# A change to a kernel

A Trainium2 kernel in raw Bass. Each change is traced through the code before it is run; then its result is given, and at the end why.

## The inputs

From the reference program:

~~~python
D_MODEL = 1024
BATCH = 1
SEQ = 512
DEPTH = 2
GRID_W = 64
MIX_WIDTH = 2 * D_MODEL
FOURIER_WIDTH = MIX_WIDTH // 2
N_FOURIER_GROUPS = 4
FOURIER_GROUP = FOURIER_WIDTH // N_FOURIER_GROUPS
ATTN_WIDTH = MIX_WIDTH - FOURIER_WIDTH
HEAD_DIM = 128
N_Q_HEADS = ATTN_WIDTH // HEAD_DIM
N_KV_HEADS = 2
Q_PER_KV = N_Q_HEADS // N_KV_HEADS
KV_WIDTH = N_KV_HEADS * HEAD_DIM
Q_BLOCK = 128
ROPE_THETA = 10000.0
ROPE_AXIS_DIM = HEAD_DIM // 2
RNN_WIDTH = MIX_WIDTH
N_RNN_BLOCKS = 16
RNN_BLOCK = RNN_WIDTH // N_RNN_BLOCKS
CONV_WIDTH = 4
CONV_LEFT = 2
RG_LRU_C = 8.0
NORM_EPS = 1e-6
EVEN_IN_WIDTH = 2 * FOURIER_WIDTH + ATTN_WIDTH + 2 * KV_WIDTH + ATTN_WIDTH
EVEN_SPLITS = (FOURIER_WIDTH,
               2 * FOURIER_WIDTH,
               2 * FOURIER_WIDTH + ATTN_WIDTH,
               2 * FOURIER_WIDTH + ATTN_WIDTH + KV_WIDTH,
               2 * FOURIER_WIDTH + ATTN_WIDTH + 2 * KV_WIDTH)
DEPTH_2 = 1
CHUNK = 64
EPS = 1e-6
GDN_HEADS = 8
GDN_DK = 128
def setup_inputs(seed=0):
    out = dict(first_inputs(seed))
    for name, value in second_inputs(seed + 1).items():
        if name != "x":
            out[name + "_2"] = value
    return out
def setup_inputs(seed=0):
    import zlib
    import numpy as np
    out = dict(_drawn_inputs(seed))
    spreads = {}
    factors = {'q_gain': 8.0,
     'k_gain': 4.675,
     'gate_a_b': 8.0,
     'gate_x_b': 5.785,
     'gdn_out_norm_w_2': 3.96,
     'hgrn_out_norm_w_2': 2.722,
     'norm_xattn_w_2': 5.196,
     'norm_mem_w_2': 5.15,
     'router_group_b_2': 64.0,
     'router_expert_b_2': 30.743,
     'final_norm_w_2': 7.628,
     'norm_ffn_w_2': 8.0}
    for name, (base, spread) in spreads.items():
        noise = np.random.default_rng([zlib.crc32(name.encode()), seed]).standard_normal(out[name].shape)
        drawn = base * np.exp(spread * noise) if base else spread * noise
        out[name] = jnp.asarray(drawn.astype(out[name].dtype))
    for name, factor in factors.items():
        out[name] = (out[name] * factor).astype(out[name].dtype)
    return out
~~~

## The kernel

This version passes the check below. Parts that the changes do not touch are left out, as marked.

~~~python
from contextlib import ExitStack
import numpy as np
import concourse.bass as bass
from concourse import mybir
F32 = mybir.dt.float32
F32R = mybir.dt.float32r
I32 = mybir.dt.int32
U32 = mybir.dt.uint32
ACT = mybir.ActivationFunctionType
ALU = mybir.AluOpType
AX = mybir.AxisListType
P = 128
SEQ = 512
NT = SEQ // P
D = 1024
KD = D // P
HD = 128
EPS = 1e-6
BIG = 1e30
GROUPS, GROUP = 4, 256
NQ, NKV = 8, 2
# ... lines 22 to 38 left out
def constants():
    out = {}
    c = np.arange(GROUP)
    ang = 2.0 * np.pi * ((c[:, None] * c[None, :]) % GROUP) / GROUP
# ... lines 43 to 51 stand in the diff
    col = (s % grid_w).astype(np.float32)[:, None] * inv[None, :]
    cos = np.concatenate([np.cos(row), np.cos(row), np.cos(col), np.cos(col)], 1)
    sin = np.concatenate([-np.sin(row), np.sin(row), -np.sin(col), np.sin(col)], 1)
    out["c_rope"] = np.stack([cos, sin]).astype(np.float32)
    i, j = np.arange(P)[:, None], np.arange(P)[None, :]
    same = lambda w: i // w == j // w
    masks = [
# ... lines 59 to 61 left out
        np.where(i <= j, 0.0, -BIG),
        np.where(i > j, 0.0, BIG),
# ... lines 64 to 69 left out
        np.ones((P, P)),
        np.broadcast_to(j, (P, P)),
# ... lines 72 to 76 left out
def build(nc, io):
    ctx = ExitStack()
    sems = {}
    REUSED = {
# ... lines 81 to 98 left out
        "xa_av": ("at_av", NQ),
        "xa_exp": ("at_exp", NQ * NT),
        "xa_pT": ("at_pT", NQ * NT),
        "xa_hi": ("at_hi", NQ),
# ... lines 103 to 129 stand in the diff
        "picked2": ("x_in1", 32),
        "picked3": ("x_in2", 32),
        "e_in4": ("x_in3", 48),
        "mem_in": ("gain_in", 32),
# ... lines 134 to 151 left out
    def after(name, n):
        return sem(name), (REUSED[name][1] + n if name in REUSED else n)
    def sem(name):
        if name in REUSED:
            name = REUSED[name][0]
        if name not in sems:
            sems[name] = ctx.enter_context(nc.semaphore(name))
        return sems[name]
# ... lines 160 to 174 left out
    def view(name, region, shape, dtype=F32, at=0):
        return nc.alloc_sbuf_tensor_at(name, shape, dtype, offset=regions + region * REG + at)
# ... lines 177 to 189 left out
    psum = [ctx.enter_context(nc.psum_tensor(f"bank{b}", [P, 512], F32)) for b in range(8)]
# ... lines 191 to 199 left out
    units, panels = [], []
# ... lines 201 to 209 left out
    def panel(srcs, evac, nj=4):
# ... lines 211 to 243 left out
    pn = {}
# ... lines 245 to 269 left out
    pn["xv"] = [panel(wcol(io["xattn_wkv_2"][0], D + c), "A", nj=MEM // P) for c in (0, 512)]
    pn["xq"] = [panel(wcol(io["xattn_wq_2"][0], c), "A") for c in (0, 512)]
    pn["xo"] = [panel(wcol(io["xattn_wo_2"][0], c), "D") for c in (0, 512)]
    resid = view("resid", 0, [P, NT, D])
    hT_hi, hT_lo = view("hT_hi", 1, [P, KD, SEQ], F32R), view("hT_lo", 2, [P, KD, SEQ], F32R)
    xs = view("xs", 3, [P, NT, D])
    prow = view("prow", 7, [P, 3, P], at=12288)
# ... lines 277 to 284 stand in the diff
    HC, HS = GROUP // 2, SEQ // 2
    ymixT = view("ymixT", 3, [P, KD, SEQ])
    fgate = view("fgate", 4, [P, KD, SEQ])
    mixf_hi, mixf_lo = view("mixf_hi", 5, [P, KD, SEQ], F32R), view("mixf_lo", 6, [P, KD, SEQ], F32R)
# ... lines 289 to 298 left out
    XC = 6
# ... lines 300 to 363 left out
    both = scratch("both", [P, NT, NE])
    before = scratch("before", [P, NT + 1, NE])
# ... lines 366 to 403 left out
    T0, T1, T2, T3 = 200, 232, 264, 296
    ABC, GG, BETA, NBETA, CUM, ECUM, EREST, SB, ELAST, PICK, DEC8 = 328, 392, 424, 456, 488, 520, 552, 584, 616, 648, 712
    qk_gain = small[:, ABC:ABC + 2 * HD].rearrange("p (k d) -> p k d", d=HD)
    def col(c, n=1):
        return small[:, c:c + n]
# ... lines 409 to 412 left out
    class Chain:
# ... lines 414 to 417 left out
            ins.then_inc(self.sem, 1)
        def wait(self):
            self.eng.wait_ge(self.sem, self.n)
        def link(self, ins):
# ... lines 422 to 431 stand in the diff
        slot = (len(units) + k) % RAW
        REUSED[f"e_in{k}"] = (f"raw_in{slot}", 16 * len(range(slot, len(units), RAW)))
    unit_free = {u["split"]: u["free"] for u in units}
    def tall_bank(p, j):
        return psum[4 + 2 * ((p - TALL) % 2) + j]
    def tall_end(p, j=1):
        return panels[p]["done"] + j + 1
    rows_at, feat_at = {}, {}
    r = f = 0
    for name, tiles, features in (("even", NT, KD), ("odd", NT, KD), ("final", NT, 0), ("mix", NT, KD), ("mem", MEM // P, KD),
# ... lines 442 to 460 left out
    def _(sp):
# ... lines 462 to 468 left out
        for u in units:
# ... lines 470 to 474 left out
            dst = raw[s][:]
            if u["src"].shape[1] == KD:
                dst = dst.rearrange("p k (h n) -> p (k h) n", h=2)
            sp.dma_start(dst, u["src"]).then_inc(sem(f"raw_in{s}"), 16)
# ... lines 479 to 525 left out
    def _(pool):
        def load(dst, src, name):
            pool.dma_start(dst, src).then_inc(sem(name), 16)
        def rows(r, k, src):
            n = src.shape[0]
            load(prow[r:r + n, k], src, "par_in")
# ... lines 532 to 542 left out
        rows(96, 1, io["gate_x_b"][0].rearrange("l r p -> (l r) p"))
        rows(0, 2, io["conv_w_2"][0].rearrange("l (r p) -> (l r) p", p=P))
        pool.wait_ge(sem("x_in3"), 16)
        pool.wait_ge(sem("raw_in1"), 16)
# ... lines 547 to 553 stand in the diff
        load(qk_gain[:, 0], io["q_gain"].to_broadcast([P, HD]), "gain_in")
        load(qk_gain[:, 1], io["k_gain"].to_broadcast([P, HD]), "gain_in")
        together(pool, 7)
        load(scan_mask[:], io["c_scan"], "late_in")
        load(out_norm[:, 0], io["gdn_out_norm_w_2"].to_broadcast([P, HD]), "late_in")
        load(out_norm[:, 1], io["hgrn_out_norm_w_2"].to_broadcast([P, HD]), "late_in")
        load(gdn_par[:, 0], io["gdn_a_log_2"].to_broadcast([P, HEADS]), "late_in")
        load(gdn_par[:, 1], io["gdn_dt_bias_2"].to_broadcast([P, HEADS]), "late_in")
        pool.wait_ge(sem("norm_rows"), at_row("odd", NT - 1))
        load(r_dram.rearrange("(t p) d -> p t d", p=P), resid[:], "resid_out")
        def gate_weights(blk):
            for g, w in enumerate(("gate_a_w", "gate_x_w")):
                load(gate_w[blk % 2][:, g], io[w][0][:, blk].rearrange("d c e -> c d e"), f"gates_in{blk % 2}")
# ... lines 567 to 590 left out
        def part(e, dst, level):
            return pool.tensor_tensor(dst, gs[e][2][:], m_level[level].unsqueeze(1).to_broadcast([P, 2, P]), ALU.mult)
        for n in range(0, 2 * HEADS, 4):
            for e in range(4):
                pool.wait_ge(sem("g_M"), 2 * (n + e) + 2)
                part(e, nm16[e][:, 1], 0).then_inc(sem("g_M16"), 1)
            for e in range(4):
                h, half = (n + e) // 2, e % 2
# ... lines 599 to 603 left out
                part(e, gs[e][0][:], 1).then_inc(sem("g_M32"), 1)
            for e in range(4):
                pool.wait_ge(*after("g_intra", n + e + 1))
                part(e, gs[e][1][:], 2).then_inc(sem("g_M64"), 1)
            for e in range(4):
                pool.wait_ge(sem("g_R4pe"), n + e + 1)
                part(e, nm16[e][:, 0], 3).then_inc(sem("g_M128"), 1)
# ... lines 611 to 615 left out
        pool.wait_ge(sem("panel_done"), last["done"] + last["nj"])
# ... lines 617 to 657 left out
    def _(pe):
        stage_n = [0]
        def stage(wait=True):
            stage_n[0] += 1
            if wait:
                together(pe, stage_n[0])
        def gemm(ps, act_in, feature, ntok=SEQ):
            for p in ps:
                pan = panels[p]
                if p >= 2:
                    old = panels[p - 2]
                    pe.wait_ge(sem("evac_act" if old["evac"] == "A" else "evac_dve"), old["at"] + old["nj"])
                for ui, m in enumerate(pan["units"]):
                    pe.wait_ge(sem("lo_done"), m + 1)
                    last_unit = ui == len(pan["units"]) - 1
                    wh, wl = w_hi[m % SPL], w_lo[m % SPL]
                    for j in range(pan["nj"]):
                        for k in range(4):
                            kk = 4 * ui + k
                            ah, al = act_in(kk)
                            first, last = kk == 0, last_unit and k == 3
                            if feature:
                                js = slice(j * P, j * P + P)
                                pairs = [(wh[:, k, js], ah), (wl[:, k, js], ah), (wh[:, k, js], al)]
                                out = psum[4 * (p % 2) + j][:, 0:ntok]
                            else:
                                js = slice(j * P, j * P + P)
                                pairs = [(ah[:, js], wh[:, k]), (ah[:, js], wl[:, k]), (al[:, js], wh[:, k])]
                                out = psum[4 * (p % 2) + j][:]
                            for x, (st, mv) in enumerate(pairs):
                                mm = pe.matmul(out, st, mv, start=first and x == 0, stop=last and x == 2)
                        if last_unit:
                            mm.then_inc(sem("panel_done"), 1)
                    if not last_unit:
                        mm.then_inc(sem("unit_used"), 1)
        def turn(name, t, fs):
            pe.wait_ge(sem("norm_rows"), at_row(name, t))
            for f in fs:
                tr = pe.transpose(norm_bank(name, f)[:, t * P:t * P + P], normed[name][:, t, f * P:f * P + P], ident)
                if t == NT - 1:
                    tr.then_inc(sem("norm_T"), 1)
        def norm(name, after_panels=None):
# ... lines 700 to 703 left out
            for half, p in enumerate(after_panels):
                pe.wait_ge(sem("evac_dve"), panels[p]["at"] + panels[p]["nj"])
                for t in range(NT - 1):
                    turn(name, t, range(4 * half, 4 * half + 4))
            turn(name, NT - 1, range(KD))
        def hT(k):
            return hT_hi[:, k], hT_lo[:, k]
        def hT_as_it_comes(name):
            there = set()
            def f(k):
# ... lines 714 to 716 left out
                return hT(k)
            return f
        stage()
        pe.wait_ge(sem("first_in"), 32)
        pe.transpose(psum[0][:, 0:KD], prow[0:KD, 0], ident[0:KD, 0:KD]).then_inc(sem("par_T"), 1)
        pe.wait_ge(sem("par_done"), 1)
# ... lines 723 to 755 stand in the diff
            g, h = i // 2, i % 2
            for k in range(2):
                mm = pe.matmul(psum[i][:], four_w[:, 2 * g + k, h * P:h * P + P], ymixT[:, 2 * g + k],
                               start=k == 0, stop=k == 1)
            mm.then_inc(sem("fw_done"), 1)
        stage(wait=False)
        pe.wait_ge(sem("fw_prod"), KD)
        gemm(pn["qkv"], hT, False)
        gemm(pn["a_gate"], hT, True)
        stage(wait=False)
        for t in range(NT):
            pe.wait_ge(sem("rope_done"), t + 1)
            for hg in range(3):
                i = 3 * t + hg
                if i in (0, 4):
                    done = panels[pn["a_gate"][i // 4]]
                    pe.wait_ge(sem("evac_act"), done["at"] + done["nj"])
                if i >= 8:
                    pe.wait_ge(sem("qkT_act"), i - 7)
                for h in range(4 * hg, min(4 * hg + 4, NQ + NKV)):
                    src = q_tok[:, t, h * HD:h * HD + HD] if h < NQ else kv_tok[:, t, (h - NQ) * HD:(h - NQ + 1) * HD]
# ... lines 777 to 815 left out
        stage(wait=False)
        norm("odd", pn["even_out"])
        stage(wait=False)
        def tall(p, act_in):
            old = panels[p - 2]
            pe.wait_ge(sem("evac_act" if old["evac"] == "A" else "evac_dve"), old["at"] + old["nj"])
# ... lines 822 to 832 left out
        def gates(blk):
            src = panels[pn["xr"][blk // 2]]
            pe.wait_ge(sem("evac_dve"), src["at"] + blk % 2 + 1)
# ... lines 836 to 848 left out
        stage(wait=False)
        def rnn_unit(o, u):
            if u == 0:
                if o == 0:
                    last = panels[pn["r_gate"][-1]]
                    pe.wait_ge(sem("evac_act"), last["at"] + last["nj"])
# ... lines 855 to 883 left out
        stage(wait=False)
# ... lines 885 to 897 left out
        def sums_of_decays():
            pe.wait_ge(*after("g_log", 1))
# ... lines 900 to 909 left out
        def bank(e, b):
            return psum[2 * e + b]
        def two(e, b, at, f, inc=None):
# ... lines 913 to 916 left out
        def two_T(e, b, at, f, inc=None):
# ... lines 918 to 959 left out
        stage(wait=False)
        last = panels[pn["qkv2"][-2]]
        pe.wait_ge(sem("evac_dve"), last["at"] + last["nj"])
# ... lines 963 to 965 left out
        pe.wait_ge(sem("evac_dve"), last["at"] + last["nj"])
# ... lines 967 to 1013 left out
        for t in range(NT):
            s_in = gstate[t % 2]
            ts = slice(t * P, t * P + P)
            if t:
                for h in range(HEADS):
# ... lines 1019 to 1022 left out
                    if h % 4 == 3:
                        mm.then_inc(sem("s_ws"), 1)
            for h in range(HEADS):
                if h % 4 == 0:
                    pe.wait_ge(*after("s_v", 2 * t + h // 4 + 1))
                    if t:
                        pe.wait_ge(*after("s_o", 2 * (t - 1) + h // 4 + 1))
# ... lines 1030 to 1041 left out
        def branch(b, w_panels):
# ... lines 1043 to 1045 left out
            for half in range(2):
                last = panels[(pn["og_" + b] + gate)[1 + half]]
                pe.wait_ge(sem("evac_act"), last["at"] + last["nj"])
# ... lines 1049 to 1063 left out
        stage(wait=False)
# ... lines 1065 to 1068 left out
        pe.wait_ge(sem("evac_act"), last["at"] + last["nj"])
# ... lines 1070 to 1108 left out
        stage(wait=False)
# ... lines 1110 to 1114 left out
        stage(wait=False)
        last = panels[pn["mix_out"][0]]
        pe.wait_ge(sem("evac_dve"), last["at"] + last["nj"])
# ... lines 1118 to 1129 left out
        pe.wait_ge(sem("evac_act"), last["at"] + last["nj"])
        norm("x")
        gemm(pn["xq"], hT_as_it_comes("x"), True)
        stage(wait=False)
        last = panels[pn["xq"][-1]]
        pe.wait_ge(sem("evac_act"), last["at"] + last["nj"])
# ... lines 1136 to 1169 left out
        stage(wait=False)
# ... lines 1171 to 1177 left out
        for half, p in enumerate(pn["xo"]):
            pe.wait_ge(sem("evac_dve"), panels[p]["at"] + panels[p]["nj"])
# ... lines 1180 to 1269 left out
    def _(act):
        stage_n = [0]
        next_hi = [0]
        def stage(wait=True):
            stage_n[0] += 1
            act.activation(mark_a[0:1, 0:1], mark_a[0:1, 1:2], ACT.Copy).then_inc(sem("act_stage"), 1)
            if wait:
                together(act, stage_n[0])
# ... lines 1278 to 1286 left out
        def gemm(ps, evac, ahead=SPL):
            for x, p in enumerate(ps):
                m0 = panels[p]["units"][0]
                hi_to(m0 + 2)
                if x and evac:
                    read(ps[x - 1], x - 1, evac)
                hi_to(m0 + len(panels[p]["units"]))
            if ahead:
                hi_to(next_hi[0] + 1)
            if evac:
                read(ps[-1], len(ps) - 1, evac)
            hi_to(panels[ps[-1]]["units"][-1] + 1 + ahead)
        def read(p, x, evac):
            for j in range(panels[p]["nj"]):
                act.wait_ge(sem("panel_done"), panels[p]["done"] + j + 1)
                ins = evac(x, j, psum[4 * (p % 2) + j])
                if panels[p]["evac"] == "A":
                    ins.then_inc(sem("evac_act"), 1)
        def to(dst, func=ACT.Copy, **kw):
# ... lines 1306 to 1312 left out
        def norm_rows(name, src, tiles=range(NT), added=None):
            for t in tiles:
                if added:
                    act.wait_ge(sem("evac_dve"), panels[added]["at"] + t + 1)
                square(name, src, t)
                root(name, t)
        def norm_T(name, g, hi, nt=NT):
            for f in range(KD):
                act.wait_ge(sem("norm_T"), feat_at[name] + (f | 1 if name == "mem" else f) + 1)
                bank = norm_bank(name, f)
                act.activation(hi[:, f], bank, ACT.Copy, scale=pcol(g + f)).then_inc(sem("norm_hi"), 1)
# ... lines 1324 to 1326 left out
        act.activation(pcol(G_EVEN, KD), psum[0][:, 0:KD], ACT.Copy).then_inc(sem("par_done"), 1)
        for t in range(NT):
            act.wait_ge(sem(f"x_in{t}"), 16)
            norm_rows("even", resid, (t,))
            if t == 1:
# ... lines 1332 to 1353 stand in the diff
            act.activation(mixf_hi[:, i], fgate[:, i], ACT.Copy).then_inc(sem("fw_hi"), 1)
        stage()
        def qkv_out(x, j, bank):
            for h in range(4 if x < 2 else NKV):
                n = j * (NQ + NKV) + 4 * x + h
                act.activation(squares[n // 32][:, n % 32], bank[:, h * HD:h * HD + HD], ACT.Square, accum_out=col(ST + n))
            return act.activation(q_tok[:, j, x * 512:x * 512 + 512] if x < 2 else kv_tok[:, j], bank[:], ACT.Copy)
# ... lines 1361 to 1364 left out
        stage(wait=False)
# ... lines 1366 to 1399 left out
        stage(wait=False)
        norm_rows("odd", resid, added=pn["even_out"][-1])
        norm_T("odd", G_ODD, hT_hi)
        stage(wait=False)
# ... lines 1404 to 1411 left out
        def gate_silu(i):
            for j in range(2):
                act.wait_ge(sem("panel_done"), tall_end(pn["r_gate"][i], j))
                act.activation(rgate[:, 2 * i + j], tall_bank(pn["r_gate"][i], j)[:], ACT.Silu).then_inc(sem("evac_act"), 1)
# ... lines 1416 to 1426 left out
        def tanhs(b):
            if b < 2:
                act.wait_ge(sem("resid_out"), 16)
            for it, c in its_of(b):
                act.wait_ge(sem("gate_sig"), 2 * it + 1)
                act.activation(rt[:, it % 8], rr[:, it % 8], ACT.Tanh, scale=col(HALF + c)).then_inc(sem("rg_tanh"), 1)
        def exps(b):
            for it, c in its_of(b):
                act.wait_ge(sem("rg_tanh"), it + 1)
                act.activation(rr[:, it % 8], rr[:, it % 8], ACT.Exp, scale=col(DECAY + c)).then_inc(sem("rg_a"), 1)
# ... lines 1437 to 1473 left out
        stage(wait=False)
# ... lines 1475 to 1498 left out
        stage(wait=False)
# ... lines 1500 to 1506 left out
        def conv2_base(n):
            p = pn["qkv2"][n]
            for j in range(2):
                f = 2 * n + j
                act.wait_ge(sem("panel_done"), tall_end(p, j))
                act.activation(qkvT[:, f], tall_bank(p, j)[:], ACT.Copy, scale=pcol(CONV2 + 72 + f)).then_inc(sem("conv2_base"), 1)
        def silu2(n):
            done = panels[pn["qkv2"][n]]
            act.wait_ge(sem("evac_dve"), done["at"] + done["nj"])
# ... lines 1516 to 1530 left out
        def gbank(e, b, at=0, n=256):
            return psum[2 * e + b][:, at:at + n].rearrange("p (x c j) -> p x c j", c=2, j=P) if n == 512 \
                else psum[2 * e + b][:, at:at + n].rearrange("p (c j) -> p c j", j=P)
        def decay_rows(n, es):
            for e in es:
                if n:
                    act.wait_ge(sem("g_M32"), n + e - 3)
                act.activation(gs[e][0][:], u_tok[:, 2 * (e % 2):2 * (e % 2) + 2, (n + e) // 2], ACT.Exp).then_inc(sem("g_EB"), 1)
        def decays(n, es, slot, name):
            for e in es:
                act.wait_ge(*after(name, n + e + 1))
                for c in range(2):
                    k = (2 * (e % 2) + c) * HEADS + (n + e) // 2
                    ins = act.activation(gs[e][slot][:, c], gs[e][slot][:, c], ACT.Exp, bias=col((GG if slot == 1 else CUM) + k),
                                         scale=1.0 if slot == 1 else -1.0)
# ... lines 1546 to 1548 left out
        for n in range(3 * HEADS // 2):
# ... lines 1550 to 1566 left out
            if n == 3:
                act.wait_ge(sem("ab_done"), 2)
                act.activation(col(ABC, 64), psum[1][:, 0:64], ACT.Copy).then_inc(sem("ab_act"), 1)
                act.wait_ge(*after("late_in", 80))
                act.wait_ge(sem("ab_act"), 2)
                act.activation(col(BETA, 32).rearrange("p (t h) -> p t h", h=HEADS), ab[:, :, HEADS:], ACT.Sigmoid).then_inc(sem("g_act"), 1)
                act.activation(col(T3, 8), gdn_par[:, 0], ACT.Exp).then_inc(sem("g_act"), 1)
                act.wait_ge(*after("g_abs", 1))
                act.activation(col(T1, 32), col(T1, 32), ACT.Exp, scale=-1.0).then_inc(sem("g_act"), 1)
            if n == 5:
                act.wait_ge(*after("g_cum", 2))
                act.activation(cum_rows[:], psum[2][0:32, 128:256], ACT.Copy).then_inc(sem("cum_out"), 1)
                act.activation(col(ECUM, 32), psum[2][:, 0:32], ACT.Exp).then_inc(sem("g_ecum"), 1)
                act.activation(col(EREST, 32), psum[3][:, 0:32], ACT.Exp).then_inc(sem("g_ecum"), 1)
# ... lines 1581 to 1588 left out
            if n == 10:
                act.wait_ge(*after("cum_back", 16))
                act.activation(col(ELAST, 32).rearrange("p (t h) -> p t h", h=HEADS), u_tok[:, :, :, P - 1], ACT.Exp).then_inc(sem("g_ecum"), 1)
# ... lines 1592 to 1594 left out
        stage(wait=False)
# ... lines 1596 to 1598 left out
        for n in range(0, 2 * HEADS, 4):
# ... lines 1600 to 1622 left out
            for e in EE:
                act.wait_ge(sem("g_uwpe"), n + e + 1)
                h, half = (n + e) // 2, e % 2
                act.activation(u_tok[:, 2 * half:2 * half + 2, h], gbank(e, 1), ACT.Copy).then_inc(sem("g_uw"), 1)
                act.activation(qkvT[:, HEADS + h, 256 * half:256 * half + 256], psum[2 * e + 1][:, 256:512], ACT.Copy).then_inc(sem("g_uw"), 1)
# ... lines 1628 to 1630 left out
        for t in range(NT):
            for hg in range(2):
                act.wait_ge(*after("s_ope", 2 * t + hg + 1))
                act.activation(u_tok[:, t, 4 * hg:4 * hg + 4], psum[2 + hg][:].rearrange("p (h d) -> p h d", d=P),
                               ACT.Copy).then_inc(sem("s_o"), 1)
        def branch(b, w_panels):
# ... lines 1637 to 1639 left out
            dst = merged if b == "a" else gate_b
# ... lines 1641 to 1658 left out
        def exps(hs):
            for h in hs:
                act.wait_ge(*after("h_q", h + 1))
                act.activation(hexp[:, h], hcum[:, h], ACT.Exp, scale=-1.0).then_inc(sem("h_en"), 1)
            for h in hs:
                act.wait_ge(*after("h_d", h + 1))
                act.activation(hcum[:, h], hcum[:, h], ACT.Exp).then_inc(sem("h_ed"), 1)
# ... lines 1666 to 1670 left out
        for h in H8:
            act.wait_ge(*after("h_cum", h + 1))
            act.activation(hexp[:, h], hcum[:, h], ACT.Exp).then_inc(sem("h_e"), 1)
            act.activation(col(DEC8 + 8 * h, 8), hcum[:, h, QC - 1::QC], ACT.Exp).then_inc(sem("h_dec"), 1)
# ... lines 1675 to 1694 left out
        stage(wait=False)
# ... lines 1696 to 1698 left out
        act.wait_ge(sem("evac_dve"), last["at"] + last["nj"])
# ... lines 1700 to 1738 left out
        stage(wait=False)
# ... lines 1740 to 1745 left out
        act.activation(logits[:, :, 0:NG], logits[:, :, 0:NG], ACT.Exp).then_inc(sem("rt_act"), 1)
        act.wait_ge(*after("rt_exp", 2))
        act.activation(weight[:, 1], weight[:, 1], ACT.Exp).then_inc(sem("rt_act"), 1)
# ... lines 1749 to 1825 left out
    def _(dve):
        own = Chain(dve, "dve_own")
        stage_n = [0]
        next_lo = [0]
        def stage(wait=True):
            stage_n[0] += 1
            dve.memset(mark_d[0:1, 0:1], 0.0).then_inc(sem("dve_stage"), 1)
            if wait:
                together(dve, stage_n[0])
        def lo_to(m_end):
            while next_lo[0] < min(m_end, len(split_of)):
                m = next_lo[0]
                dve.wait_ge(sem("hi_done"), m + 1)
                dve.tensor_tensor(w_lo[m % SPL][:], raw[split_of[m] % RAW][:], f32(w_hi[m % SPL][:]),
                                  ALU.subtract).then_inc(sem("lo_done"), 1)
                next_lo[0] += 1
        def gemm(ps, evac, ahead=SPL, before_last=None, read_last=True):
            for x, p in enumerate(ps):
                m0 = panels[p]["units"][0]
                lo_to(m0 + 2)
                if x and evac:
                    read(ps[x - 1], x - 1, evac)
                lo_to(m0 + len(panels[p]["units"]))
            if ahead:
                lo_to(next_lo[0] + 1)
            if before_last:
                before_last()
            if evac and read_last:
                read(ps[-1], len(ps) - 1, evac)
            lo_to(panels[ps[-1]]["units"][-1] + 1 + ahead)
# ... lines 1856 to 1858 left out
        def read_one(p, x, j, evac):
            dve.wait_ge(sem("panel_done"), panels[p]["done"] + j + 1)
# ... lines 1861 to 1869 left out
        def scale(name, src, t, rows=None, gain=None):
# ... lines 1871 to 1878 left out
        def norm_rows(name, src, tiles=range(NT), add=None, **kw):
            for x, t in enumerate(tiles):
                if add:
                    add(t)
                if x:
                    scale(name, src, tiles[x - 1], **kw)
                variance(name, t)
            scale(name, src, tiles[-1], **kw)
        def norm_T(name, g, hi, lo, nt=NT):
            for f in range(KD):
                dve.wait_ge(sem("norm_hi"), feat_at[name] + (f | 1 if name == "mem" else f) + 1)
                bank = norm_bank(name, f)
                dve.scalar_tensor_tensor(lo[:, f], bank, pcol(g + f), f32(hi[:, f]), ALU.mult, ALU.subtract).then_inc(sem("norm_lo"), 1)
# ... lines 1892 to 1899 left out
            own.link(dve.scalar_tensor_tensor(out, out, 1.0, e, ALU.add, ALU.mult))
            own.link(dve.tensor_scalar(tmp, z, 0.0, None, ALU.max))
            own.link(dve.scalar_tensor_tensor(out, out, 2.0, tmp, ALU.mult, ALU.add))
        own(dve.memset(mark_d[:], 0.0))
# ... lines 1904 to 1910 stand in the diff
        lo_to(1)
# ... lines 1912 to 1923 stand in the diff
        dve.wait_ge(sem("lam_exp"), 1)
        own.link(dve.tensor_scalar(col(T0, 32), pcol(LAM, 32), -1.0, None, ALU.mult))
        softplus(col(T0, 32), col(T1, 32), col(DECAY, 32), col(HALF, 32), 32)
        own.link(dve.tensor_scalar(col(HALF, 32), col(DECAY, 32), 4.0, None, ALU.mult))
        own.link(dve.tensor_scalar(col(DECAY, 32), col(DECAY, 32), -8.0, None, ALU.mult))
# ... lines 1929 to 1943 stand in the diff
            dve.tensor_tensor(fgate[:, i], psum[i][:], fgate[:, i], ALU.mult).then_inc(sem("fw_prod"), 1)
        for i in range(KD):
            dve.wait_ge(sem("fw_hi"), i + 1)
            dve.tensor_tensor(mixf_lo[:, i], fgate[:, i], f32(mixf_hi[:, i]), ALU.subtract)
# ... lines 1948 to 1950 left out
        dve.wait_ge(sem("evac_act"), last["at"] + last["nj"])
# ... lines 1952 to 1957 left out
        for t in range(NT):
            if t in (1, 2):
                lo_to(next_lo[0] + 1)
# ... lines 1961 to 1979 left out
        def row_max(i):
            dve.wait_ge(sem("at_sc"), i + 1)
            own.link(dve.tensor_reduce(col(T0 + i % 32), psum[i % 4][:], AX.X, ALU.max))
            dve.tensor_scalar(col(T0 + i % 32), col(T0 + i % 32), -HD ** -0.5, None, ALU.mult).then_inc(sem("at_max"), 1)
# ... lines 1984 to 2006 left out
        stage(wait=False)
# ... lines 2008 to 2011 left out
        stage(wait=False)
        def conv(i):
            for j in range(2):
                f = 2 * i + j
                bank, x = tall_bank(pn["xr"][i], j), xc[:, f % XC]
# ... lines 2017 to 2022 left out
                tap(3, slice(0, SEQ - 1), slice(1, SEQ)).then_inc(sem("evac_dve"), 1)
# ... lines 2024 to 2027 left out
        def recurrence(blk):
            dve.wait_ge(sem("rg_sqrt"), blk // 2 + 1)
            for it in (2 * blk, 2 * blk + 1):
# ... lines 2031 to 2035 left out
                back = slice(None, None, -1) if it % 2 else slice(None)
# ... lines 2037 to 2039 left out
            src = panels[pn["r_gate"][blk // 2]]
            dve.wait_ge(sem("evac_act"), src["at"] + blk % 2 + 1)
            dve.tensor_tensor(rgate[:, blk], rgate[:, blk], h, ALU.mult).then_inc(sem("rg_prod"), 1)
        def rnn_lo(k):
            dve.wait_ge(sem("rp_hi"), k + 1)
            dve.tensor_tensor(rp_lo[:, 4 * k:4 * k + 4], rgate[:, 4 * k:4 * k + 4], f32(rp_hi[:, 4 * k:4 * k + 4]),
                              ALU.subtract).then_inc(sem("rp_lo"), 1)
# ... lines 2047 to 2066 left out
        stage(wait=False)
# ... lines 2068 to 2091 left out
        stage(wait=False)
        dve.wait_ge(*after("final_in", 16))
        add = added(pn["odd_out"])
# ... lines 2095 to 2106 left out
        def conv2(n):
            p = pn["qkv2"][n]
            for j in range(2):
                f, bank = 2 * n + j, tall_bank(p, j)
# ... lines 2111 to 2120 left out
        def decays():
            dve.wait_ge(*after("late_in", 80))
# ... lines 2123 to 2125 left out
            dve.scalar_tensor_tensor(col(T1, 32), col(T0, 32), -1.0, col(T0, 32), ALU.mult, ALU.max).then_inc(sem("g_abs"), 1)
# ... lines 2127 to 2131 left out
            dve.tensor_copy(col(T0, 1), col(GG, 1)).then_inc(sem("g_log"), 1)
# ... lines 2133 to 2146 left out
        def gbank(e, b, at=0):
# ... lines 2148 to 2174 left out
        for n in range(3 * HEADS // 2):
# ... lines 2176 to 2184 left out
            if n == 1:
                dve.wait_ge(sem("ab_hi"), 1)
                dve.tensor_tensor(wab_lo[:], w_ab[:], f32(wab_hi[:]), ALU.subtract).then_inc(sem("ab_lo"), 1)
            if n == 3:
                decays()
            if n == 5:
# ... lines 2191 to 2195 left out
                dve.tensor_copy(col(T0, 1), col(CUM, 1)).then_inc(sem("g_ready"), 1)
# ... lines 2197 to 2206 left out
        stage(wait=False)
# ... lines 2208 to 2248 left out
        for t in range(NT):
            s_in, s_out = gstate[t % 2], gstate[(t + 1) % 2]
            for hg in range(2):
                hs = slice(4 * hg, 4 * hg + 4)
                if t:
                    dve.wait_ge(*after("s_ws", 2 * (t - 1) + hg + 1))
                    dve.wait_ge(*after("s_ds", 2 * (t - 1) + hg + 1))
                    dve.tensor_tensor(vnew[:, hs], u_tok[:, t, hs], psum[hg][:].rearrange("p (h d) -> p h d", d=P),
                                      ALU.subtract).then_inc(sem("s_v"), 1)
                else:
                    dve.tensor_copy(vnew[:, hs], u_tok[:, t, hs]).then_inc(sem("s_v"), 1)
# ... lines 2260 to 2272 left out
        def branch(b, w_panels):
# ... lines 2274 to 2290 left out
            dve.wait_ge(sem("evac_act"), last["at"] + last["nj"])
# ... lines 2292 to 2295 left out
            for f in range(KD):
# ... lines 2297 to 2299 left out
                dve.tensor_tensor(y_lo[:, f], psum[4 * (gate[1 - f // 4] % 2) + f % 4][:], f32(y_hi[:, f]), ALU.subtract).then_inc(sem("y_lo"), 1)
# ... lines 2301 to 2303 left out
            else:
# ... lines 2305 to 2308 left out
                def merged_lo(k):
                    dve.wait_ge(*after("mg_hi", k + 1))
                    dve.tensor_tensor(mg_lo[:, 4 * k:4 * k + 4], merged[:, 4 * k:4 * k + 4], f32(mg_hi[:, 4 * k:4 * k + 4]),
                                      ALU.subtract).then_inc(sem("mg_lo"), 1)
# ... lines 2313 to 2319 left out
        def scale_keys(hs):
# ... lines 2321 to 2323 left out
            for h in hs:
# ... lines 2325 to 2330 left out
                dve.tensor_tensor(cum, col(T0 + 8 * h, 8).unsqueeze(2).to_broadcast([P, SEQ // QC, QC]), cum, ALU.subtract).then_inc(sem("h_d"), 1)
# ... lines 2332 to 2336 left out
        dve.wait_ge(sem("evac_act"), last["at"] + last["nj"])
# ... lines 2338 to 2346 left out
        dve.wait_ge(sem("evac_act"), last["at"] + last["nj"])
# ... lines 2348 to 2378 left out
        stage(wait=False)
# ... lines 2380 to 2388 left out
        def xrow_max(i):
            dve.wait_ge(*after("xa_sc", i + 1))
            own.link(dve.tensor_reduce(col(T0 + i), psum[i % 4][:, 0:MEM], AX.X, ALU.max))
            dve.tensor_scalar(col(T0 + i), col(T0 + i), -XD ** -0.5, None, ALU.mult).then_inc(sem("xa_max"), 1)
        def xhead_lo(h):
            for c in range(2):
                dve.wait_ge(*after("xa_hi", 2 * h + c + 1))
                dve.tensor_tensor(xo_lo[:, 2 * h + c], psum[6 + c][:], f32(xo_hi[:, 2 * h + c]),
                                  ALU.subtract).then_inc(sem("xa_lo"), 1)
# ... lines 2398 to 2410 left out
        def gu_lo(b, us):
            for u in us:
                dve.wait_ge(sem("gu_hi"), 4 * b + u + 1)
                dve.tensor_tensor(e_lo[u][:], eraw[u][:], f32(e_hi[u][:]), ALU.subtract).then_inc(sem("gu_lo"), 1)
        stage(wait=False)
# ... lines 2416 to 2451 left out
        dve.tensor_tensor(logits[:, :, 0:NG], logits[:, :, 0:NG], bc(g_max, NG), ALU.subtract).then_inc(sem("rt_exp"), 1)
# ... lines 2453 to 2455 left out
        dve.tensor_tensor(weight[:, 1], v2, v1, ALU.subtract).then_inc(sem("rt_exp"), 1)
# ... lines 2457 to 2464 left out
        pos, _, first, further, r = per_t[0:5]
        eid = per_t[8]
        extra, total, start, _ = per_e
# ... lines 2468 to 2513 left out
        def d_lo(b, us):
            for u in us:
                dve.wait_ge(sem("d_hi"), 2 * b + u + 1)
                dve.tensor_tensor(e_lo[4 + u][:], eraw[4 + u][:], f32(e_hi[4 + u][:]), ALU.subtract).then_inc(sem("d_lo"), 1)
# ... lines 2518 to 2523 left out
        def x_lo(b):
            dve.wait_ge(sem("x_hi"), b + 1)
            dve.tensor_tensor(bT[:, :, 1], psum[2][:].rearrange("p (k r) -> p k r", r=BLK), f32(bT[:, :, 0]),
                              ALU.subtract).then_inc(sem("x_lo"), 1)
# ... lines 2528 to 2580 left out
    io = {name: nc.dram_tensor(name, a.shape, mybir.dt.from_np(a.dtype), kind="ExternalInput").ap()
          for name, a in arrays.items()}
# ... lines 2583 to 2586 left out
~~~

## The check

Each version is built for the chip and then run in the instruction-level simulator with its race detector on. The run must end, and the outputs must be finite and agree with the reference within bounds. A version can fail by a data race, a semaphore race, a deadlock, NaN or inf, wrong values, a read of memory that it has not written, or a refusal by the build. The simulator fills memory that was never written with NaN and refuses most reads of bytes that still belong to an earlier tile.

## Change 1, to the kernel above

~~~diff
--- before.py
+++ after.py
@@ -43,9 +43,15 @@
     half = GROUP // 2
     out["c_dft_c"] = (np.concatenate([np.cos(ang)[:, :half + 1], np.sin(ang)[:, 1:half]], 1) / np.sqrt(GROUP)).astype(np.float32)
     s = np.arange(SEQ)
-    ang = 2.0 * np.pi * ((s[:, None] * s[None, :]) % SEQ) / SEQ
     half = SEQ // 2
-    out["c_dft_s"] = (np.concatenate([np.cos(ang)[:, :half + 1], -np.sin(ang)[:, 1:half]], 1) / np.sqrt(SEQ)).astype(np.float32)
+    quarter = half // 2
+    def turn(k, s):
+        return 2.0 * np.pi * ((s[:, None] * k[None, :]) % SEQ) / SEQ
+    even, odd = np.arange(0, half + 1, 2), np.arange(1, half, 2)
+    low, up = np.arange(quarter), np.arange(1, quarter + 1)
+    out["c_dft_s"] = (np.concatenate([np.cos(turn(even, low)), np.cos(turn(odd, low)), -np.sin(turn(odd, up)),
+                                      -np.sin(turn(even[1:-1], up))], 1) / np.sqrt(SEQ)).astype(np.float32)
+    out["c_dft_q"] = (np.cos(turn(even, up[-1:])) / np.sqrt(SEQ)).astype(np.float32)
     grid_w, axis = 64, HD // 2
     inv = (np.float32(10000.0) ** (-np.arange(0, axis, 2, dtype=np.float32) / np.float32(axis))).astype(np.float32)
     row = (s // grid_w).astype(np.float32)[:, None] * inv[None, :]
@@ -103,27 +109,28 @@
         "xa_max": ("at_max", NQ * NT),
         "xa_norm": ("at_norm", NQ * NT),
         "xa_lo": ("at_prod", NQ),
-        "s_v": ("z_dve", 2 * KD),
+        "s_v": ("z_dve", 2 * GROUPS),
         "s_new": ("fw_prod", KD),
         "mg_lo": ("rope_done", NT),
         "l2_mul": ("rg_floor", 2 * RB // BATCH),
-        "g_abs": ("lam_abs", 1),
-        "g_log": ("lb_diff", 1),
+        "lb_diff": ("lam_abs", 1),
+        "g_abs": ("lam_abs", 2),
+        "g_log": ("lam_abs", 3),
         "l2_var": ("qk_var", 1),
-        "s_o": ("z_act", 2 * KD),
+        "s_o": ("z_act", 4 * GROUPS),
         "mg_hi": ("fw_hi", KD),
         "l2_sq": ("ix", 2 * RB),
         "l2_std": ("qk_std", 1),
         "g_act": ("lam_exp", 1),
         "g_ecum": ("lb_sig", 1),
-        "s_ws": ("z_done", GROUPS * NT // 2),
+        "s_ws": ("z_done", GROUPS),
         "s_ope": ("y_done", KD),
         "s_ds": ("fw_done", KD),
         "l2_ss": ("par_T", 4),
         "g_cum": ("gate_done", 4 * RB),
         "router_in": ("h_saved", 16),
         "last_in": ("h_back", 16),
-        "late_in": ("dft_in", 80),
+        "late_in": ("dft_in", 96),
         "out_saved": ("x_in0", 64),
         "final_in": ("rope_in", 16),
         "picked0": ("x_in0", 48),
@@ -277,8 +284,11 @@
     normed = {"even": xs, "odd": view("xs_odd", 4, [P, NT, D]), "final": view("xs_final", 7, [P, NT, D]), "x": xs, "ffn": xs, "last": xs}
     normed["mix"] = normed["final"]
     finT = view("finT", 3, [P, KD, SEQ])
-    zz = view("zz", 4, [P, NT, GROUPS, 2, 2, P])
-    dft_s = view("dft_s", 6, [P, NT, SEQ])
+    z_re, z_im = view("z_re", 4, [P, GROUPS, 2, 2, P]), view("z_im", 4, [P, GROUPS, 2, 2, P], at=8192)
+    z_q = view("z_q", 5, [1, GROUPS, 2, P])
+    folds = [view(f"folds{b}", 5, [P, 2, SEQ], at=4096 + 4096 * b) for b in range(2)]
+    dft_s = view("dft_s", 6, [P, SEQ])
+    dft_q = view("dft_q", 6, [1, SEQ // 4 + 1], at=4096)
     four_w = view("four_w", 7, [P, KD, GROUP])
     y_odd = view("y_odd", 6, [P, KD, SEQ // 2 - 1], at=8192)
     dft_c = view("dft_c", 7, [P, 2, GROUP], at=8192)
@@ -422,10 +432,11 @@
             self(ins)
             self.wait()
     def z_parts(i):
-        g, t = i // (NT // 2), 2 * (i % (NT // 2))
-        bank, z = psum[i][:].rearrange("p (t c) -> p t c", c=GROUP), zz[:, t:t + 2, g]
-        return ((z[:, :, 0, 0], bank[:, :, 0:HC]), (z[:, :, 0, 1, 1:], bank[:, :, HC + 1:]),
-                (z[:, :, 1, 0], bank[:, :, HC:0:-1]), (z[:, :, 1, 1, 1:], bank[:, :, GROUP - 1:HC:-1]))
+        g = i
+        re, im = psum[g][:, 0:2 * (HC + 1)].rearrange("p (x c) -> p x c", c=HC + 1), psum[g][:, 2 * (HC + 1):].rearrange("p (x c) -> p x c", c=HC - 1)
+        return (((z_re[:, g, 0], re[:, :, 0:HC]), (z_re[:, g, 1], re[:, :, HC:0:-1])),
+                ((z_im[:, g, 0, :, 1:], im), (z_im[:, g, 1, :, 1:], im[:, :, ::-1])),
+                ((z_q[:, g, 0], psum[4 + g][0:1, 0:HC]), (z_q[:, g, 1], psum[4 + g][0:1, HC:0:-1])))
     def qkT_bank(i):
         return psum[(4 * (pn["a_gate"][0] % 2) + i) % 8]
     for k in range(RAW):
@@ -547,7 +558,8 @@
         load(masks[:, 1:], io["c_masks"][1:].rearrange("k p n -> p k n"), "dft_in")
         load(tokid[:], io["c_tok"], "dft_in")
         load(dft_c[:], io["c_dft_c"].rearrange("(k p) n -> p k n", p=P), "dft_in")
-        load(dft_s[:], io["c_dft_s"].rearrange("(t p) n -> p t n", p=P), "dft_in")
+        load(dft_s[:], io["c_dft_s"], "dft_in")
+        load(dft_q[:], io["c_dft_q"], "dft_in")
         load(four_w[:], io["fourier_w"][0].rearrange("g (k p) e -> p (g k) e", p=P), "dft_in")
         load(rope[:], io["c_rope"].rearrange("r (t p) n -> p r t n", p=P), "rope_in")
         together(pool, 1)
@@ -723,33 +735,53 @@
         norm("even")
         gemm(pn["f_in"], hT_as_it_comes("even"), True)
         stage(wait=False)
-        pe.wait_ge(sem("dft_in"), 16 * 5)
-        for i in range(GROUPS * NT // 2):
-            g = i // (NT // 2)
-            if i % 4 == 0:
-                done = panels[pn["f_in"][i // 4]]
+        pe.wait_ge(sem("dft_in"), 16 * 6)
+        RE, IM = slice(0, HC + 1), slice(HC + 1, GROUP)
+        def channels(g):
+            if g == 0:
+                done = panels[pn["f_in"][0]]
                 pe.wait_ge(sem("evac_act"), done["at"] + done["nj"])
-            for tt in range(2):
-                t = 2 * (i % (NT // 2)) + tt
+            pe.wait_ge(sem("folded"), g + 1)
+            at = 0
+            for x, part in enumerate((RE, RE, IM, IM)):
+                n = part.stop - part.start
                 for k in range(2):
-                    mm = pe.matmul(psum[i][:, tt * GROUP:tt * GROUP + GROUP], finT[:, 2 * g + k, t * P:t * P + P], dft_c[:, k],
-                                   start=k == 0, stop=k == 1)
+                    pe.matmul(psum[g][:, at:at + n], finT[:, 2 * g + k, x * P:x * P + P], dft_c[:, k, part], start=k == 0, stop=k == 1)
+                at += n
+        def quarter(g):
+            if g:
+                pe.wait_ge(sem("par_done"), g + 1)
+            for k in range(2):
+                mm = pe.matmul(psum[4 + g][0:1, RE], finT[:, 2 * g + k, SEQ - 1:SEQ], dft_c[:, k, RE], start=k == 0, stop=k == 1)
             mm.then_inc(sem("z_done"), 1)
-        pe.wait_ge(sem("z_act"), 2 * KD)
-        pe.wait_ge(sem("z_dve"), 2 * KD)
+        channels(0)
+        done = panels[pn["f_in"][1]]
+        pe.wait_ge(sem("evac_act"), done["at"] + done["nj"])
         pe.wait_ge(sem("par_in"), 16 * 11)
         for k, n in enumerate((104, 128, 96)):
             pe.transpose(psum[5 + k][:, 0:n], prow[0:n, k], ident[0:n, 0:n]).then_inc(sem("par_T"), 1)
+        quarter(0)
+        for g in range(1, GROUPS):
+            channels(g)
+            quarter(g)
         for i in range(KD):
             g, h = i // 2, i % 2
-            if i >= 5:
-                pe.wait_ge(sem("par_done"), i - 3)
-            for r, c in ((0, slice(0, HS + 1)), (1, slice(HS + 1, SEQ))):
-                for t in range(NT):
-                    mm = pe.matmul(psum[i][:, c], zz[:, t, g, h, r], dft_s[:, t, c], start=t == 0, stop=t == NT - 1)
-            mm.then_inc(sem("y_done"), 1)
-        stage()
-        gemm(pn["f_gate"], hT, True)
+            n = min(i, GROUPS - 1)
+            pe.wait_ge(sem("z_act"), 4 * n + 4)
+            pe.wait_ge(sem("z_dve"), 2 * n + 2)
+            c = [0, HC + 1, GROUP + 1, GROUP + 1 + HC, SEQ]
+            pe.matmul(psum[i][:, 0:HS + 1:2], z_re[:, g, h, 0], dft_s[:, c[0]:c[1]], start=True, stop=False)
+            pe.matmul(psum[i][:, 0:HS + 1:2], z_q[:, g, h], dft_q[:], start=False, stop=True)
+            pe.matmul(psum[i][:, 1:HS:2], z_re[:, g, h, 1], dft_s[:, c[1]:c[2]], start=True, stop=True)
+            pe.matmul(psum[i][:, HS + 1:SEQ:2], z_im[:, g, h, 0], dft_s[:, c[2]:c[3]], start=True, stop=True)
+            pe.matmul(psum[i][:, HS + 2:SEQ:2], z_im[0:P - 1, g, h, 1], dft_s[0:P - 1, c[3]:c[4]], start=True, stop=True).then_inc(sem("y_done"), 1)
+        stage(wait=False)
+        pe.wait_ge(sem("y_mix"), 4)
+        pe.wait_ge(sem("y_odd"), 4)
+        gemm(pn["f_gate"][0:1], hT, True)
+        pe.wait_ge(sem("y_mix"), KD)
+        pe.wait_ge(sem("y_odd"), KD)
+        gemm(pn["f_gate"][1:2], hT, True)
         old = panels[pn["f_gate"][-1]]
         pe.wait_ge(sem("evac_act"), old["at"] + old["nj"])
         for i in range(KD):
@@ -1332,22 +1364,23 @@
                 hi_to(1)
         norm_T("even", G_EVEN, hT_hi)
         gemm(pn["f_in"], to(lambda x, j: finT[:, 4 * x + j]))
-        stage()
-        for i in range(0, GROUPS * NT // 2, 2):
-            act.wait_ge(sem("z_done"), i + 1)
-            for dst, src in z_parts(i):
-                act.activation(dst, src, ACT.Copy).then_inc(sem("z_act"), 1)
+        stage(wait=False)
         for k, (r, n, c) in enumerate(((KD, 104 - KD, KD), (0, 128, PAR1), (0, 96, PAR2))):
             act.wait_ge(sem("par_T"), k + 2)
             act.activation(pcol(c, n), psum[5 + k][:, r:r + n], ACT.Copy).then_inc(sem("par_done"), 1)
-        act.wait_ge(sem("lam_abs"), 1)
-        act.activation(col(T1, 32), col(T0, 32), ACT.Exp, scale=-1.0).then_inc(sem("lam_exp"), 1)
-        act.wait_ge(sem("lb_diff"), 1)
-        act.activation(col(T3, 8), col(T2, 8), ACT.Sigmoid).then_inc(sem("lb_sig"), 1)
+        for g in range(GROUPS):
+            act.wait_ge(sem("z_done"), g + 1)
+            real, _, quarter = z_parts(g)
+            for dst, src in real + quarter:
+                act.activation(dst, src, ACT.Copy).then_inc(sem("z_act"), 1)
         for i in range(KD):
             act.wait_ge(sem("y_done"), i + 1)
             act.activation(y_odd[:, i], psum[i][:, HS + 1:SEQ], ACT.Copy).then_inc(sem("y_odd"), 1)
-        stage()
+        stage(wait=False)
+        act.wait_ge(sem("lam_abs"), 1)
+        act.activation(col(T1, 32), col(T0, 32), ACT.Exp, scale=-1.0).then_inc(sem("lam_exp"), 1)
+        act.wait_ge(*after("lb_diff", 1))
+        act.activation(col(T3, 8), col(T2, 8), ACT.Sigmoid).then_inc(sem("lb_sig"), 1)
         gemm(pn["f_gate"], to(lambda x, j: fgate[:, 4 * x + j], ACT.Silu))
         for i in range(KD):
             act.wait_ge(sem("fw_prod"), i + 1)
@@ -1904,7 +1937,7 @@
         own(dve.memset(mark_a[:], 0.0))
         own.link(dve.memset(small[:], 0.0))
         own(dve.memset(col(PICK + HEADS - 1), 1.0))
-        own(dve.memset(zz[:, :, :, :, 1, 0:1], 0.0))
+        own(dve.memset(z_im[:, :, :, :, 0:1], 0.0))
         own.wait()
         stage()
         norm_rows("even", resid, (0, 1))
@@ -1912,12 +1945,43 @@
         norm_rows("even", resid, (2, 3))
         dve.wait_ge(sem("par_done"), 1)
         norm_T("even", G_EVEN, hT_hi, hT_lo)
-        gemm(pn["f_in"], None)
-        stage()
-        for i in range(1, GROUPS * NT // 2, 2):
-            dve.wait_ge(sem("z_done"), i + 1)
-            for dst, src in z_parts(i):
+        def fold_pair(g):
+            x, t = finT[:, 2 * g:2 * g + 2], folds[g % 2]
+            done = panels[pn["f_in"][g // 2]]
+            dve.wait_ge(sem("evac_act"), done["at"] + 2 * (g % 2) + 2)
+            own(dve.tensor_tensor(t[:, :, 1:HS], x[:, :, 1:HS], x[:, :, SEQ - 1:HS:-1], ALU.add))
+            own(dve.tensor_tensor(t[:, :, HS + 1:SEQ], x[:, :, 1:HS], x[:, :, SEQ - 1:HS:-1], ALU.subtract))
+            own(dve.tensor_copy(t[:, :, 0:HS + 1:HS], x[:, :, 0:SEQ:HS]))
+            own.wait()
+            Q = HS // 2
+            own(dve.tensor_tensor(x[:, :, 0:Q], t[:, :, 0:Q], t[:, :, HS:Q:-1], ALU.add))
+            own(dve.tensor_tensor(x[:, :, Q:HS], t[:, :, 0:Q], t[:, :, HS:Q:-1], ALU.subtract))
+            own(dve.tensor_tensor(x[:, :, HS:HS + Q - 1], t[:, :, HS + 1:HS + Q], t[:, :, SEQ - 1:HS + Q:-1], ALU.add))
+            own(dve.tensor_tensor(x[:, :, HS + Q:SEQ - 1], t[:, :, HS + 1:HS + Q], t[:, :, SEQ - 1:HS + Q:-1], ALU.subtract))
+            own.wait()
+            dve.tensor_copy(x[:, :, HS + Q - 1:SEQ:Q], t[:, :, HS + Q:0:-HS]).then_inc(sem("folded"), 1)
+        def first_folds():
+            fold_pair(0)
+            fold_pair(1)
+        gemm(pn["f_in"], None, ahead=1, before_last=first_folds)
+        stage(wait=False)
+        fold_pair(2)
+        fold_pair(3)
+        for g in range(GROUPS):
+            dve.wait_ge(sem("z_done"), g + 1)
+            for dst, src in z_parts(g)[1]:
                 dve.tensor_copy(dst, src).then_inc(sem("z_dve"), 1)
+            if g == 0:
+                lo_to(next_lo[0] + 1)
+        for i in range(KD):
+            dve.wait_ge(sem("y_odd"), i + 1)
+            even, odd = psum[i][:, 1:HS], y_odd[:, i]
+            s, back = slice(1, HS), slice(SEQ - 1, HS, -1)
+            plus, minus = (s, back) if i % 2 == 0 else (back, s)
+            dve.tensor_tensor(ymixT[:, i, plus], even, odd, ALU.add)
+            dve.tensor_tensor(ymixT[:, i, minus], even, odd, ALU.subtract)
+            dve.tensor_copy(ymixT[:, i, 0:SEQ:HS], psum[i][:, 0:HS + 1:HS]).then_inc(sem("y_mix"), 1)
+        stage(wait=False)
         dve.wait_ge(sem("par_done"), 4)
         dve.scalar_tensor_tensor(col(T0, 32), pcol(LAM, 32), -1.0, pcol(LAM, 32), ALU.mult, ALU.max).then_inc(sem("lam_abs"), 1)
         dve.tensor_tensor(col(T2, 8), pcol(LB, 8), pcol(LB + 8, 8), ALU.subtract).then_inc(sem("lb_diff"), 1)
@@ -1929,15 +1993,6 @@
         dve.wait_ge(sem("lb_sig"), 1)
         own.link(dve.tensor_copy(col(LBC, 8), col(T3, 8)))
         own.link(dve.tensor_scalar(col(OML, 8), col(T3, 8), -1.0, 1.0, ALU.mult, ALU.add))
-        for i in range(KD):
-            dve.wait_ge(sem("y_odd"), i + 1)
-            even, odd = psum[i][:, 1:HS], y_odd[:, i]
-            s, back = slice(1, HS), slice(SEQ - 1, HS, -1)
-            plus, minus = (s, back) if i % 2 == 0 else (back, s)
-            dve.tensor_tensor(ymixT[:, i, plus], even, odd, ALU.add)
-            dve.tensor_tensor(ymixT[:, i, minus], even, odd, ALU.subtract)
-            dve.tensor_copy(ymixT[:, i, 0:SEQ:HS], psum[i][:, 0:HS + 1:HS])
-        stage()
         gemm(pn["f_gate"], None)
         for i in range(KD):
             dve.wait_ge(sem("fw_done"), i + 1)
~~~

### Trace

1. Hunks, in order.
 - `constants()`: `c_dft_s` becomes [128, 512], and `c_dft_q` [1, 129] is new.
 - `REUSED`: new bases for `z_dve`, `z_act`, `z_done` and `dft_in`. `lb_diff` and `g_log` move onto `lam_abs`, where the base of `g_abs` rises from 1 to 2.
 - Views: `z_re`/`z_im` in region 4, `z_q`/`folds` in region 5, smaller `dft_s` plus `dft_q` in region 6.
 - `z_parts`: a real, imaginary and quarter part per group.
 - Pool: one more `dft_in` load.
 - PE: `channels`, `quarter`, five matmuls per y bank, and `f_gate` split by `y_mix`/`y_odd` waits.
 - ACT: real and quarter copies, and the lambda work moved later.
 - DVE: memset of `z_im`, `fold_pair`, imaginary copies, and the y mix moved earlier. Several `stage()` calls lose their wait.

2. Is the fold algebra right? With HS=256 and Q=128, `t[1:256]` holds x[s]+x[512-s] and `t[257:512]` holds the differences o[s]. `t[0]` and `t[256]` are copies.
 - x[0:128] = t[0:128] + t[256..129], for even cosines; x[128:256] is the difference, for odd cosines.
 - x[256:383] = o[1..127] + o[255..129], for odd sines; x[384:511] is the difference, for even sines.
 - The last copy has sources `HS + Q:0:-HS` = 384, 128 and destinations 383, 511. So o[128] closes the odd sine block and t[128] becomes the quarter sample.
 - At s=128 odd cosines and even sines vanish, so `z_q` is needed only for even cosines, and `z_im[0:P - 1, ..., 1]` drops row 127 correctly.

3. Do the columns match? The widths of `c_dft_s` are 129+128+128+127=512, cut by `c=[0,129,257,385,512]`. Outputs are 0:257:2 (129), 1:256:2 (128), 257:512:2 (128) and 258:512:2 (127), which is the old layout of sine k at column 256+k. `low` is 0..127 and `up` is 1..128, agreeing with the rows. Values hold.

4. Does a later `start=True` spoil a sum in the same bank? In y bank i the accumulating pair is `start=True` then the K=1 matmul with `start=False`, finished before the next start. The Trainium skill's PSUM page says first_mm clears bits over the bank, not data, so finished columns stay. In `channels`, offsets 0, 129, 258, 385 end at 512, each a closed pair. Strided outputs set bits only on their own columns. The K=1 operands both start at partition 0.

5. Do the views collide? `z_re` and `z_im` take 4*2*2*128*4 = 8192 bytes each, filling region 4. `z_q` takes 4096, and the folds take 4096..8191 and 8192..12287. `dft_s` takes 2048, `dft_q` 516 at 4096, and `y_odd` starts at 8192. All are disjoint. Column 0 of `z_im` is cleared by the memset, and columns 1: by the DVE copies. `z_q` gets both halves from ACT.

6. Is folding in place ordered? Group 0 waits evac_act at+2, group 1 at+4, and groups 2 and 3 the same on panel 1. The first three DVE operations end in `own.wait()` before x is overwritten. Four more and `own.wait()` precede the copy carrying `folded`, so `folded` ≥ g+1 covers all of group g. The write of `folds[0]` by group 2 follows the read by group 0 on the same FIFO engine, with group 1's waits in between.

7. Counts: z_done 4, z_act 4*(2+2)=16, z_dve 4*2=8, matching the new bases. Six loads give 96 on `dft_in`. `lam_abs` takes lam (1), lb (2), g_abs (3), g_log (4), all from DVE. `after("lb_diff", 1)` therefore waits for 2. `folded` and `y_mix` are new semaphores while `lb_diff` goes. The total number is in left-out lines.

8. Can it deadlock? DVE runs lo_to(4), lo_to(5), then folds 0 and 1. Those need panel 0's ACT evacuation, which needs no later DVE work. quarter(0) needs no par_done; quarter(1..3) wait for 2, 3, 4, which ACT supplies after par_T. After z_done 1, DVE makes another lo, reaching 6, so `f_gate` panel 0 has units 4 and 5. The lambda exchange comes after ACT's y_odd loop and DVE's y_mix loop on both sides. RAW and SPL are not printed, but no cycle appears in the printed waits.

9. Do removed stage waits expose a buffer? `fgate` overwrites `z_re`/`z_im` only after panel_done, which follows all y matmuls in PE order. `ymixT` overwrites `finT` only after y_odd, hence after y_done and every channel matmul. `f_gate` panel 0 waits y_mix 4 and y_odd 4 for banks 0..3, panel 1 waits 8 for banks 4..7. The fourier matmuls come after y_mix 8. These close.

10. PE writes to banks. channels(0) uses bank 0 after panel 0 is evacuated; transposes and quarters use 4..7 after panel 1. y bank i waits z_act 4n+4 and z_dve 2n+2 with n=min(i,3): i=0 needs 4 and 2, i=3 needs 16 and 8, i=7 the same. Both readers of the bank are done. No writer collides.

11. Do the two readers share a bank? On z_done ≥ 1, ACT issues `(z_re[:, g, 0], re[:, :, 0:HC])` from `psum[0]`. On the same z_done ≥ 1, DVE issues `(z_im[:, g, 0, :, 1:], im)`, also from `psum[0]`, on all four quadrants. For g=1, 2, 3 both wait z_done g+1 and read `psum[g]`. ACT never waits z_dve and DVE never waits z_act in these loops, so nothing orders them. The old code gave even banks to ACT and odd banks to DVE.

12. Is a read beside a read harmful? The PSUM page of the Trainium skill says ScalarE and VectorE reading one bank × quadrant at once raise `PSUM_COLLISION`, disjoint columns included, with wrong data. The y loop is different: DVE waits y_odd i+1 before reading `psum[i]`, while ACT moves to the next bank. So the z evacuation is the exposed place. Whether the detector counts read against read is not shown by printed code.

13. Weighing. Arithmetic, counts, layouts and waits close. What remains is the unordered ACT and DVE reads of `psum[g]`, a bank conflict by the stated hardware rule. A pass would rest on the detector ignoring two reads; the riskiest other access, the in-place fold of `finT`, is closed by `own.wait()` and `folded`. The forecast is a bank conflict, held with moderate doubt.

Verdict before the run: it fails with a data race (chance of passing: 50 in 100).

### Result

The version failed with a data race.

~~~text
PsumBankConflict: PSUM bank conflict (core 0): DVE READ(bank0) and the earlier Activation READ(bank0) both use PSUM bank 0, partitions 0-31, and nothing orders them: the earlier instruction is Activation instruction #38 and engine DVE is only synchronized with Activation instructions through #31.
Prior Instruction I-10549 : ACT Activation out=[dt.float32@z_re_72_set+256:[[2048, 128], [1, 256]]] in=[dt.float32@bank0_set+128:[[512, 128], [129, 2], [-1, 128]], 0, 1, 0] func=ActivationFunctionType.Copy  update:S[z_act]++1
Current Instruction I-13146 : DVE TensorCopy wait:S[z_done]>=1 out=[dt.float32@z_im_73_set+1:[[2048, 128], [128, 2], [1, 127]]] in=[dt.float32@bank0_set+258:[[512, 128], [1, 254]]]  update:S[z_dve]++1
~~~

## Trying a fix

Step 11 found it: Activation #38 copies `re` out of bank0 and the DVE copies `im`, both after z_done>=1 alone. The DVE must also wait for the two real copies, z_act 4*g+2. PE then needs no new wait.

~~~diff
--- before.py
+++ after.py
@@ -1970,4 +1970,5 @@
         for g in range(GROUPS):
             dve.wait_ge(sem("z_done"), g + 1)
+            dve.wait_ge(sem("z_act"), 4 * g + 2)
             for dst, src in z_parts(g)[1]:
                 dve.tensor_copy(dst, src).then_inc(sem("z_dve"), 1)
~~~

ACT raises z_act four times a group, the first two for its only reads of `psum[g]`, so 4*g+2 orders those before the DVE reads for every g. ACT waits for no z_dve, so no cycle appears, and no count changes. The y banks are already handed over by y_odd. The remaining risk is a second fault hidden behind the early stop, in the removed stage waits or the left-out lines. Chance of passing: 83 in 100.

The patched version passed the check.

The pass confirms that DVE's imaginary copies of a group, held behind ACT's two real copies of it, no longer meet them unordered; the patched version was not run on a chip. It cures the fault and gives up the overlap of the two engines on one bank. The forecast's "its only reads of `psum[g]`" holds for that loop alone: ACT reads `psum[i]` again for `y_odd`, after `y_done`. No printed line shows another place to mend.

## Why change 1 failed

The PSUM page of the Trainium skill decides the case: no two of TensorE, ScalarE and VectorE may use one bank × quadrant at once, reads against reads included. Before the change, ACT copied z out of the even banks and DVE out of the odd ones, so each bank had one reader in that evacuation.

A chip can be harmed: by the same page, overlapping reads raise `PSUM_COLLISION`, end with status 1004 and mostly return wrong data. Not run on a chip.

The trace in hindsight. The forecast was right. Steps 11 and 12 decided it and hold: one found the pair of readers, the other the rule for two reads. The result settles the doubt in step 12: the detector does count read against read, already at group 0. Step 8 rested partly on left-out lines, since RAW, SPL and the unit list are not printed, and step 7 left the semaphore total open. The patched version keeps the folds, matrices, counts and removed stage waits, which supports steps 2 to 9 in the simulator only.

To carry over. When a change splits the evacuation of PSUM between ACT and DVE by part of a bank instead of by whole bank, check that something orders the two engines on each bank and quadrant, even if both only read disjoint columns.
